# A change to a kernel

A Trainium2 kernel in raw Bass. Each change is traced through the code before it is run; then its result is given, and at the end why.

## The inputs

From the reference program:

~~~python
D_MODEL = 1024
BATCH = 1
SEQ = 512
DEPTH = 2
N_A_LAYERS = DEPTH // 2
N_B_LAYERS = DEPTH - N_A_LAYERS
EPS = 1e-6
A_HEADS = 8
A_DK = 128
A_DV = 256
A_QK_W = A_HEADS * A_DK
A_V_W = A_HEADS * A_DV
A_CONV_CH = 2 * A_QK_W + A_V_W
A_IN_W = A_CONV_CH + A_V_W + 2 * A_HEADS
CONV_W = 4
CHUNK = 64
B_Q_HEADS = 32
B_KV_HEADS = 4
B_GROUP = B_Q_HEADS // B_KV_HEADS
B_HD = 64
B_W = B_Q_HEADS * B_HD
B_KV_W = B_KV_HEADS * B_HD
WINDOW = 128
BLOCK = 128
N_BUCKETS = 32
MAX_DIST = 128
N_MIXERS = 2
POOL_WINDOWS = (2, 4, 8, 16)
N_POOL_GROUPS = len(POOL_WINDOWS)
POOL_GROUP_DIM = D_MODEL // N_POOL_GROUPS
CONV_KERNEL = 31
D_FF = ((8 * D_MODEL // 3 + 255) // 256) * 256
RMS_EPS = 1e-6
LN_EPS = 1e-5
FFN_RESIDUAL_WEIGHT = 0.5
N_POOL_LAYERS = len(range(0, DEPTH, N_MIXERS))
N_CONV_LAYERS = len(range(1, DEPTH, N_MIXERS))
_drawn_inputs = setup_inputs
def setup_inputs(seed=0):
    out = dict(first_inputs(seed))
    for name, value in second_inputs(seed + 1).items():
        if name != "x":
            out[name + "_2"] = value
    return out
def setup_inputs(seed=0):
    import zlib
    import numpy as np
    out = dict(_drawn_inputs(seed))
    spreads = {}
    factors = {'a_norm': 2.756,
     'a_o_gain': 4.891,
     'kv_norm': 8.0,
     'k_gain': 8.0,
     'b_norm': 8.0,
     'b_q_gain': 8.0,
     'b_sinks': 64.0,
     'pool_b_2': 200.0,
     'conv_b_pw1_2': 200.0,
     'conv_b_dw_2': 200.0,
     'conv_ln_b_2': 200.0,
     'conv_b_pw2_2': 200.0,
     'norm_g_2': 8.0,
     'ffn_w_in_2': 4.272,
     'ffn_w_out_2': 4.262,
     'pool_w_2': 2.956,
     'pool_scale_2': 32.184,
     'conv_w_pw1_2': 35.339,
     'conv_w_dw_2': 35.662,
     'conv_ln_g_2': 64.0,
     'conv_w_pw2_2': 26.998}
    for name, (base, spread) in spreads.items():
        noise = np.random.default_rng([zlib.crc32(name.encode()), seed]).standard_normal(out[name].shape)
        drawn = base * np.exp(spread * noise) if base else spread * noise
        out[name] = __import__('jax').numpy.asarray(drawn.astype(out[name].dtype))
    for name, factor in factors.items():
        out[name] = (out[name] * factor).astype(out[name].dtype)
    return out
~~~

## The kernel

This version passes the check below. Parts that the changes do not touch are left out, as marked.

~~~python
import math
from contextlib import ExitStack
import numpy as np
import concourse.bass as bass
from concourse import mybir
F32 = mybir.dt.float32
F32R = mybir.dt.float32r
ACT = mybir.ActivationFunctionType
ALU = mybir.AluOpType
P = 128
D = 1024
T = 512
KC = D // P
TC = T // P
A_HEADS, A_DK, A_DV, TAPS = 8, 128, 256, 4
A_QK_W, A_V_W = A_HEADS * A_DK, A_HEADS * A_DV
A_Z0 = 2 * A_QK_W + A_V_W
A_AB0 = A_Z0 + A_V_W
A_PAIRS = A_HEADS // 2
# ... lines 20 to 30 left out
POOL_PAD = 8
LEVELS = 5
BK = 32
TILE = 2048
# ... lines 35 to 41 stand in the diff
TILES = A_TILES + "II" + B_TILES
T_KV = len(A_TILES)
T_B = T_KV + 2
T_FF = [len(TILES)]
TILES += FF_TILES
T_POOL = len(TILES)
TILES += "P"
T_FF.append(len(TILES))
TILES += FF_TILES
T_FF.append(len(TILES))
TILES += FF_TILES
T_PW1 = len(TILES)
TILES += "I" * 8
T_PW2 = len(TILES)
# ... lines 56 to 71 stand in the diff
    def __init__(self, sem, names):
        self.sem, self.names = sem, names
        self.n, self.pos, self.next = len(names), {x: k for k, x in enumerate(names)}, 0
        assert len(self.pos) == self.n
# ... lines 76 to 83 left out
    def wait(self, eng, name, i=0):
        eng.wait_ge(self.sem, i * self.n + (self.n + self.pos[name] + 1))
    def before(self, eng, name, i=0):
# ... lines 87 to 110 left out
def build(nc, x, a_norm, a_w_in, a_conv, a_A_log, a_dt_bias, a_o_gain, a_w_out, kv_norm, w_kv,
# ... lines 112 to 115 left out
    with ctx:
        def sb(name, shape, dt=F32, into=ctx):
            return into.enter_context(nc.sbuf_tensor(name, shape, dt))
        def sem(name):
            return ctx.enter_context(nc.semaphore(name))
        xT = sb("xT", [P, KC, T])
# ... lines 122 to 126 left out
        a_hi = sb("a_hi", [P, 2, 2, T], F32R)
        a_lo = sb("a_lo", [P, 2, 2, T], F32R)
# ... lines 129 to 159 left out
        with ExitStack() as s:
# ... lines 161 to 177 left out
            z_gate = sb("z_gate", [P, 4, T], into=s)
# ... lines 179 to 228 left out
        ps = ctx.enter_context(nc.psum_tensor("ps", [P, 8, T], F32))
# ... lines 230 to 232 left out
        chunk_done = sem("chunk_done")
        in_free = sem("in_free")
        out_free = sem("out_free")
        pair_ready = sem("pair_ready")
        a_hi_ready = sem("a_hi_ready")
# ... lines 238 to 264 left out
        def cols256(w, c):
            return w[:, c].rearrange("(k p) n -> p k n", p=P)
        def rows256(w, r):
            return w[r, :].rearrange("(k p) n -> p k n", p=P)
        def load(sp, t, src, i=None, period=0):
            sp.wait_ge(lo_done, at(lambda u: u - 2 + SPLIT_CREDIT + 1, t, i, period))
            n = 1024 if len(src.shape) == 3 and src.shape[1] == 2 else 256
            dst = w_raw[:, t % 2].rearrange("p (k n) -> p k n", n=n)
            sp.dma_start(dst, src).then_inc(raw_loaded[t % 2], 16)
        def round_tile(act, t, i=None, period=0):
            act.wait_ge(raw_loaded[t % 2], at(lambda u: 16 * (u // 2 + 1), t, i, period))
            if t >= 2 or i is not None:
                act.wait_ge(chunk_done, at(lambda u: chunks_before(u - 1) + CHUNK_CREDIT, t, i, period))
            nc.scalar.activation(w_hi[:, t % 2], w_raw[:, t % 2], ACT.Copy).then_inc(hi_done, 1)
        def split_tile(dve, t, i=None, period=0):
            dve.wait_ge(hi_done, at(lambda u: u + 1, t, i, period))
            nc.vector.tensor_tensor(w_lo[:, t % 2], w_raw[:, t % 2], w_hi[:, t % 2].bitcast(F32),
                                    ALU.subtract).then_inc(lo_done, 1)
        def arriving(pe, h_from, wh, wl, banks, read=None, behind={}):
            for k in range(KC):
                pe.wait_ge(h_ready, h_from + k + 1)
                for c in range(2):
                    w, dst = slice(k * 256 + c * P, k * 256 + c * P + P), ps[:, banks[c]]
# ... lines 288 to 290 left out
                    if k == KC - 1:
                        ins.then_inc(chunk_done, 1)
# ... lines 293 to 296 left out
        def products(dst, terms):
            for k, (wh, wl, xh, xl) in enumerate(terms):
                last = k == len(terms) - 1
# ... lines 300 to 303 left out
        def pe_tile(pe, t, i=None, period=0, h_from=None, all_free=False, between=None, read=None, behind={}):
            kind, slot = TILES[t], t % 2
            pe.wait_ge(lo_done, at(lambda u: u + 1 + SPLIT_CREDIT, t, i, period))
            wh, wl = w_hi[:, slot], w_lo[:, slot]
            if kind == "I":
                bank = 2 * ((in_before(t) // 2) % 2)
                pe.wait_ge(in_free, at(in_before, t, i, period) + (IN_CREDIT if all_free else IN_CREDIT - 2))
                if h_from is not None:
                    arriving(pe, h_from, wh, wl, (bank, bank + 1), read, behind)
                    return
                for c in range(2):
                    terms = []
                    for k in range(KC):
                        w = slice(k * 256 + c * P, k * 256 + c * P + P)
                        terms.append((wh[:, w], wl[:, w], h_hi[:, k], h_lo[:, k]))
                    products(ps[:, bank + c], terms).then_inc(chunk_done, 1)
                    if c == 0 and between is not None:
                        between()
            else:
                pe.wait_ge(pair_ready, at(lambda u: pairs_before(u) + 1, t, i, period))
                buf = pairs_before(t) % 2
                for n in range(8):
                    pe.wait_ge(out_free, at(out_before, t, i, period) + (n - 4 + OUT_CREDIT + 1))
                    terms = []
                    for k in range(2):
                        w = slice(k * D + n * P, k * D + n * P + P)
                        terms.append((wh[:, w], wl[:, w], a_hi[:, buf, k], a_lo[:, buf, k]))
                    products(ps[:, 4 + n % 4], terms).then_inc(chunk_done, 1)
        def add_chunks(dve, t, ns, i=None, period=0, scale=1.0, bias=None, stat=None):
            for n in ns:
                dve.wait_ge(chunk_done, at(chunks_before, t, i, period) + (n + 1 + CHUNK_CREDIT))
# ... lines 335 to 342 left out
        def wait_chunk(eng, t, c, i=None, period=0):
            eng.wait_ge(chunk_done, at(chunks_before, t, i, period) + (c + 1 + CHUNK_CREDIT))
        def out_added(eng, t, n):
            eng.wait_ge(out_free, out_before(t) + n + 1 + OUT_CREDIT)
        def in_all_free(eng, t, i=None, period=0):
            eng.wait_ge(in_free, at(in_before, t, i, period) + IN_CREDIT)
        def out_all_free(eng, t, i=None, period=0):
            eng.wait_ge(out_free, at(out_before, t, i, period) + OUT_CREDIT)
        def act_squares(act, m, ready, src=None):
            for n in range(KC):
# ... lines 353 to 359 left out
                nc.scalar.activation(n_sq[:, n % 2], (xT if src is None else src)[:, n], ACT.Square).then_inc(sq_ready, 1)
# ... lines 361 to 375 left out
        def act_root(act, m, e=0, bank=6):
# ... lines 377 to 380 left out
            nc.scalar.activation(tok[:, 0:4], ps[:, bank, 0:4], ACT.Sqrt, bias=eps[:, e:e + 1],
                                 scale=1.0 / D).then_inc(root_ready, 1)
        def dve_sum(dve, m, n):
# ... lines 384 to 386 left out
            nc.vector.tensor_tensor(n_sum[:], n_sq[:, 0] if n == 1 else n_sum[:], n_sq[:, n % 2],
                                    ALU.add).then_inc(sum_ready, 2 if n == 1 else 1)
# ... lines 389 to 403 left out
        def dve_rstd(dve, m, copied=False, meanwhile=None):
            dve.wait_ge(sq_ready, 8 * m + 8)
            dve.wait_ge(sum_ready, 7 * m + 7)
            nc.vector.tensor_tensor(n_sum[:], n_sum[:], n_sq[:, (KC - 1) % 2], ALU.add).then_inc(total_ready, 1)
# ... lines 408 to 433 left out
        def act_h(act, q, after={}):
            for n in range(KC):
                act.wait_ge(hf_ready, 8 * SCALED.index(q) + n + 1)
                nc.scalar.activation(h_hi[:, n], n_h[:, n % 2], ACT.Copy).then_inc(h_hi_ready, 1)
                if n in after:
                    after[n]()
        def act_gained(act, m, q, t, gain, last=None):
            for n in range(KC):
                out_added(act, t, n)
                nc.scalar.activation(h_hi[:, n], xT[:, n], ACT.Copy, scale=col(*gain(n))).then_inc(h_hi_ready, 1)
# ... lines 444 to 449 left out
                nc.scalar.activation(n_sq[:, n % 2], xT[:, n], ACT.Square).then_inc(sq_ready, 1)
# ... lines 451 to 470 left out
        NA = len(A_BODY)
        heads = (0, 1)
        lv = range(1, LEVELS)
        ROWS = [slice(BK * n, BK * n + BK) for n in range(4)]
        gates_dve = Marks(sem("gates_dve"), ["z", "pos", "u", "um1", "lost", "rinv", "corr", "l2",
                                             "sp", "g", "ncum", "neg", "be"])
        gates_act = Marks(sem("gates_act"), ["abc", "beta", "abs", "exp", "ln", "alog", "grow", "brow", "cum", "kdec", "last"])
# ... lines 478 to 495 left out
        a_dve = Marks(sem("a_dve"), [f"nrm{c}" for c in (2, 3, 0, 1)]
# ... lines 497 to 502 left out
                      + [f"gt{a}{d}" for a in heads for d in range(2)])
        a_gp = Marks(sem("a_gp"), [f"msk{a}" for a in heads] + ["zero"] + [f"osum{a}" for a in heads])
        QKV = range(8)
# ... lines 506 to 516 stand in the diff
            gates_pe.done("abT", products(ps[0:16, 6], [(wab_hi[:, k], wab_lo[:, k], h_hi[:, k], h_lo[:, k])
                                                        for k in range(KC)]))
            fill(4)
            gates_act.wait(pe, "abc")
# ... lines 521 to 536 left out
        def act_gates(act):
            g = gate
            gates_pe.wait(act, "abT")
            gates_act.done("abc", nc.scalar.activation(masked[0:16, 0], ps[0:16, 6], ACT.Copy))
# ... lines 541 to 562 left out
        def dve_gates(dve):
# ... lines 564 to 583 left out
            gates_dve.done("l2", v.tensor_tensor(g["t1"][:], g["t1"][:], g["t2"][:], ALU.add))
            gates_dve.wait(dve, "l2")
            gates_dve.done("sp", v.tensor_tensor(g["t1"][:], g["t1"][:], g["t3"][:], ALU.add))
            gates_dve.wait(dve, "sp")
            gates_act.wait(dve, "alog")
            gates_dve.done("g", v.scalar_tensor_tensor(g["g"][:], g["t1"][:], -1.0, wide(a_neg), ALU.mult, ALU.mult))
        def dve_decays(dve):
# ... lines 591 to 596 left out
            gates_dve.done("neg", v.tensor_tensor(g["t3"][:], tot, g["neg_cum"][:], ALU.add))
# ... lines 598 to 601 left out
        def gate_col(name, i, a):
            return gate[name][:, :, bass.ds(i * 2 + a, 1)]
        def pe_filler(pe, tiles, i=None, period=0, h_from=None):
            def parts():
                for u in tiles:
                    pe.wait_ge(lo_done, at(lambda w: w + 1 + SPLIT_CREDIT, u, i, period))
                    wh, wl = w_hi[:, u % 2], w_lo[:, u % 2]
                    if h_from is not None and u == tiles[0]:
                        pe.wait_ge(in_free, in_before(u) + IN_CREDIT - 2)
                        arriving(pe, h_from, wh, wl, (0, 1))
# ... lines 612 to 617 stand in the diff
                            w, dst = slice(k * 256 + c * P, k * 256 + c * P + P), ps[:, c]
                            nc.tensor.matmul(dst, wh[:, w], h_hi[:, k], start=k == 0, stop=False)
                            nc.tensor.matmul(dst, wh[:, w], h_lo[:, k], start=False, stop=False)
                            ins = nc.tensor.matmul(dst, wl[:, w], h_hi[:, k], start=False, stop=k == KC - 1)
                            if k == KC - 1:
                                ins.then_inc(chunk_done, 1)
                            yield
            left = parts()
            def emit(n=None):
                while n is None or n > 0:
                    if next(left, left) is left:
                        break
                    n = None if n is None else n - 1
            return emit
# ... lines 632 to 637 left out
        def pe_a_first(pe):
            n = pe_filler(pe, range(4), h_from=0)
# ... lines 640 to 642 left out
            pe_cumulate(pe)
            n()
        def pe_a(pe, i):
            mm, tr = nc.tensor.matmul, nc.tensor.transpose
# ... lines 647 to 654 stand in the diff
                a_pe.done(f"ss{c}", mm(ps[:, (6, 7, 4, 5)[c]], ones[:], square[:, c], start=True, stop=True))
            fill(8)
            for a in heads:
# ... lines 658 to 671 left out
            fill(1 if last_pair(i) else 2)
# ... lines 673 to 680 left out
            ahead = 1 if last_pair(i) else 3
            for l in lv:
                fill(ahead)
# ... lines 684 to 713 left out
            fill(ahead + 1)
            a_dve.wait(pe, "U5", i)
            a_act.wait(pe, "blocks", i)
            lo, hi = slice(0, 2 * BK), slice(2 * BK, P)
# ... lines 718 to 721 left out
            fill(ahead)
# ... lines 723 to 734 left out
            for c in range(TC):
                for a in heads:
                    b = ps[:, 4 + a, 0:A_DV]
                    if c:
                        a_dve.wait(pe, f"S{c - 1}{a}", i)
                        a_act.wait(pe, f"nw{a}", i)
                    ins = mm(b, v(inv_T, a, c), v_beta[:, a, c], start=True, stop=c == 0)
# ... lines 742 to 748 stand in the diff
                        a_act.wait(pe, "nw1", i)
                    for d in range(2):
                        b = pb((2, 3, 6, 7)[2 * a + d], c)
                        if c:
                            mm(b, state[:, a, d * P:d * P + P], v(qn, a, c), start=True, stop=False)
                        ins = mm(b, v_new[:, a, d * P:d * P + P], v(qk_T, a, c), start=c == 0, stop=True)
                    a_pe.done(f"o{c}{a}", ins)
                if c < TC - 1:
# ... lines 757 to 764 stand in the diff
                    mm(ps[:, 4 + a], ones[:], square[:, 2 * a], start=True, stop=False)
                    ins = mm(ps[:, 4 + a], ones[:], square[:, 2 * a + 1], start=False, stop=True)
                else:
                    a_gp.wait(pe, f"osum{a}", i)
# ... lines 769 to 776 stand in the diff
            else:
                t, r, period = a_tile_at(2 + c // 2, i)
                wait_chunk(act, t, c % 2, r, period)
            if c >= 2:
                n_dve.wait(act, f"cv{c - 2}{TAPS - 1}", i)
            elif not isinstance(i, int):
                n_dve.before(act, f"cv{c + 6}{TAPS - 1}", i)
            nc.scalar.activation(conv_in[:, c % 2, TAPS - 1:], ps[:, c % 2], ACT.Copy).then_inc(in_free, 1)
# ... lines 785 to 787 left out
        def act_a_first(act):
            n_act.begin(act, n_act.n)
            round_tile(act, 1)
            for c in (0, 1):
                act_take_q(act, c, -1)
            round_tile(act, 2)
# ... lines 794 to 796 left out
            round_tile(act, 3)
# ... lines 798 to 802 left out
            round_tile(act, 4)
            for c in (2, 3):
                act_silu(act, c, -1)
            for c in (6, 7):
# ... lines 807 to 813 stand in the diff
                fn(z_gate[:, c], ps[:, c % 2], ACT.Silu).then_inc(in_free, 1)
            def take(c):
# ... lines 816 to 829 stand in the diff
                a_act.done(f"ln{c}", fn(square[:, c], ps[:, (6, 7, 4, 5)[c]], ACT.Ln, bias=eps[:, e:e + 1], scale=scale))
            for c in (2, 3, 0, 1):
                a_act.wait(act, f"ln{c}", i)
                a_act.done(f"rs{c}", fn(square[:, c], square[:, c], ACT.Exp, scale=-0.5))
            act.wait_ge(gate_loaded, i * 32 + 32)
            for a in heads:
                a_act.done(f"eg{a}", fn(expg[:, a], g_wide[:, a], ACT.Exp))
            for a in heads:
                a_gp.wait(act, f"msk{a}", i)
                for c in range(TC):
                    ins = fn(decay[:, a, c * P:c * P + P], masked[:, a, c * P:c * P + P], ACT.Exp,
                             bias=gate["neg_cum"][:, c, bass.ds(i * 2 + a, 1)])
                a_act.done(f"d{a}", ins)
# ... lines 843 to 854 stand in the diff
            a_dve.wait(act, "T4", i)
            for n in range(2):
                ins = fn(pairs_of(hinv[ROWS[n]], 64)[:, :, n * BK:n * BK + BK], pairs_of(binv[ROWS[n]], BK), ACT.Copy)
            a_act.done("blocks", ins)
            for n, r in enumerate(ROWS):
                ins = fn(tiles_of(inv_T[r], n), pairs_of(binv_T[r], BK), ACT.Copy)
            a_act.done("dg", ins)
            take(1)
            rounded(4)
            for a in heads:
                a_pe.wait(act, f"nw{a}", i)
                a_act.done(f"nw{a}", fn(neg_wT[:, a], ps[:, 2 + a], ACT.Copy, scale=-1.0))
            for c in range(TC):
                for a in heads:
                    a_pe.wait(act, f"vn{c}{a}", i)
                    if c:
                        a_pe.wait(act, f"sn{c - 1}{a}", i)
                    a_act.done(f"vn{c}{a}", fn(v_new[:, a], ps[:, 4 + a, 0:A_DV], ACT.Copy))
# ... lines 873 to 880 stand in the diff
                a_pe.wait(act, f"o{TC - 1}{a}", i)
                for d in range(2):
                    a_act.done(f"os{a}{d}", fn(square[:, 2 * a + d], ps[:, (2, 3, 6, 7)[2 * a + d]], ACT.Square))
            take(4)
            for a in heads:
                a_pe.wait(act, f"os{a}", i)
                a_act.done(f"oln{a}", fn(square[:, 2 * a + 1], ps[:, 4 + a], ACT.Ln, bias=eps[:, 0:1], scale=1.0 / A_DV))
            for a in heads:
# ... lines 889 to 909 stand in the diff
                dve.wait_ge(a_hi_ready, at(lambda u: 2 * pairs_before(u), t, i, period) + (d + 1))
                ins = nc.vector.tensor_tensor(a_lo[:, buf, d], src[:, d], a_hi[:, buf, d].bitcast(F32), ALU.subtract)
            ins.then_inc(pair_ready, 1)
        def dve_tap(dve, c, j, i, n=None):
            v = nc.vector
            if j == 0:
                if n is None:
                    t, r, period = a_tile_at(2 + c // 2, i)
                else:
                    t, r, period = c // 2, None, 0
                dve.wait_ge(in_free, at(in_before, t, r, period) + (2 + IN_CREDIT))
            w = (0, 8)[c == 2] if c < 4 else 16 + c - 4
            step = 2 if c < 4 else 4
            for u in range(2):
                src = conv_in[:, u, j:j + T]
                row = PARAMS["a_conv"] + j * 32 + w + u
                tap = cols[:, row:row + 1] if n is not None else cols[:, bass.ds(i * step + (row + step), 1)]
                dst = qkv[:, c + u]
                if j == 0:
                    ins = v.tensor_scalar(dst, src, tap, None, ALU.mult)
                else:
                    n_dve.wait(dve, f"cv{c + u}{j - 1}", i)
                    ins = v.scalar_tensor_tensor(dst, src, tap, dst, ALU.mult, ALU.add)
                n_dve.done(f"cv{c + u}{j}", ins)
        def dve_a_first(dve):
            def convolved(c):
                for j in range(TAPS):
                    dve_tap(dve, c, j, -1, 0)
            n_dve.begin(dve, n_dve.n)
            split_tile(dve, 1)
            dve.wait_ge(conv_pad, 1)
            convolved(0)
            split_tile(dve, 2)
            dve_gates(dve)
            convolved(2)
            split_tile(dve, 3)
            dve_decays(dve)
            dve_relative(dve)
            convolved(4)
            split_tile(dve, 4)
# ... lines 950 to 967 stand in the diff
                dst = qn[:, c] if c < 2 else qkv[:, c]
                a_dve.done(f"nrm{c}", v.scalar_tensor_tensor(dst, qkv[:, c], 1.0 / A_DK if c < 2 else 0.125, square[:, c],
                                                             ALU.mult, ALU.mult))
# ... lines 971 to 1005 left out
            for l in lv:
# ... lines 1007 to 1010 left out
                elif l == 2:
                    keys(1)
                else:
                    values(l - 3)
                a_pe.wait(dve, f"X{l}", i)
                a_dve.done(f"U{l}", v.tensor_tensor(binv_T, binv_T, ps[:, 5, 0:8 * BK], ALU.subtract))
# ... lines 1017 to 1027 stand in the diff
            for n in (0, 2):
# ... lines 1029 to 1040 stand in the diff
                    if c == 0:
                        ins = v.tensor_copy(state[:, a], ps[:, 4 + a, A_DV:])
                    else:
# ... lines 1044 to 1051 stand in the diff
                t, r, period = a_tile_at(a, i)
                for d in range(2):
                    dve.wait_ge(in_free, at(in_before, t, r, period) + (d + 1 + IN_CREDIT))
                    a_act.wait(dve, f"os{a}{d}", i)
# ... lines 1056 to 1071 stand in the diff
            split(7)
            if last:
                add_chunks(dve, t, range(4, 8), r, period)
                split_tile(dve, T_KV)
# ... lines 1076 to 1086 left out
            split_tile(dve, 4 + NA, i, NA)
# ... lines 1088 to 1154 left out
        def act_kv(act):
            fn = nc.scalar.activation
            round_tile(act, T_B)
            for c in range(2):
                act.wait_ge(in_free, in_before(T_KV) + c + 1 + IN_CREDIT)
# ... lines 1160 to 1183 left out
        def dve_kv(dve):
# ... lines 1185 to 1192 left out
            def taken(c):
                wait_chunk(dve, T_KV + c // 2, c % 2)
                v.tensor_tensor(kvf[:, c], ps[:, c], n_rstd[:], ALU.mult).then_inc(in_free, 1)
# ... lines 1196 to 1236 left out
        def pe_b(pe, j, pp):
            mm, tr = nc.tensor.matmul, nc.tensor.transpose
            m = lambda name, ins: b_pe.done(f"{name}{pp}", ins)
            last = last_step(j, pp)
            fill = (lambda n: None) if last else pe_filler(pe, (T_B + 2 + 3 * pp, T_B + 3 + 3 * pp), j, NB)
            def scores(b):
# ... lines 1243 to 1248 left out
                else:
                    b_dve.wait(pe, f"add{b - 1}{pp}", j)
# ... lines 1251 to 1307 left out
        def act_q_take(act, c, t, i, j, pp):
            wait_chunk(act, t, c, i, NB)
            q_act.done(f"sq{c}{pp}", nc.scalar.activation(q_sq[:, c], ps[:, c], ACT.Square))
            nc.scalar.activation(q_cur[:, 1 - pp, c], ps[:, c], ACT.Copy).then_inc(in_free, 1)
        def act_z_take(act, c, t, i, pp):
            wait_chunk(act, t, c, i, NB)
            nc.scalar.activation(zb_gate[:, 1 - pp, c], ps[:, c], ACT.Silu).then_inc(in_free, 1)
# ... lines 1315 to 1330 left out
        def act_b(act, j, pp):
            fn = nc.scalar.activation
            t = T_B + 2 + 3 * pp
            last = last_step(j, pp)
# ... lines 1335 to 1361 left out
            def operand():
                for c in range(2):
                    b_dve.wait(act, f"gt{c}{pp}", j)
                    fn(a_hi[:, pp, c], zb_gate[:, pp, c], ACT.Copy).then_inc(a_hi_ready, 1)
# ... lines 1366 to 1380 left out
        def dve_b(dve, j, pp):
            v = nc.vector
            t = T_B + 2 + 3 * pp
            last = last_step(j, pp)
# ... lines 1385 to 1461 left out
        def ff_silu(act, t, c, i=None):
            act.wait_ge(in_free, at(in_before, t, i, 6) + (c + 1 + IN_CREDIT))
# ... lines 1464 to 1473 left out
        def ff_round(act, f, t, i=None):
            for c in range(2):
                act.wait_ge(in_free, at(in_before, t, i, 6) + (c + 3 + IN_CREDIT))
                buf = a_buf(f, t)
                nc.scalar.activation(a_hi[:, buf, c], f_hid[:, c], ACT.Copy).then_inc(a_hi_ready, 1)
# ... lines 1479 to 1502 left out
        def ff_scale(dve, t, c, i=None):
            wait_chunk(dve, t, c, i, 6)
            nc.vector.tensor_tensor(f_gate[:, c], ps[:, c], n_rstd[:], ALU.mult).then_inc(in_free, 1)
        def ff_product(dve, f, t, s, i=None):
            n = pairs_before(a_tile(f, t))
            dve.wait_ge(pair_ready, n if i is None else i * 2 + n)
            for c in range(2):
                wait_chunk(dve, t + 1, c, i, 6)
                dve.wait_ge(f_gated, f_count(f, s, c, i))
                nc.vector.tensor_tensor(f_hid[:, c], f_gate[:, c], ps[:, 2 + c], ALU.mult).then_inc(in_free, 1)
        def ff_pair(dve, f, t, i=None):
            u = a_tile(f, t)
            base, buf = pairs_before(u), pairs_before(u) % 2
            for d in range(2):
                n = 2 * base + d + 1
                dve.wait_ge(a_hi_ready, n if i is None else i * 4 + n)
                ins = nc.vector.tensor_tensor(a_lo[:, buf, d], f_hid[:, d], a_hi[:, buf, d].bitcast(F32), ALU.subtract)
            ins.then_inc(pair_ready, 1)
# ... lines 1521 to 1557 left out
        def gp_pool_consts(pool):
# ... lines 1559 to 1566 left out
            for g in range(4):
# ... lines 1568 to 1570 left out
                for x in [*range(w // 2), *range(T - w // 2 + 1, T)]:
                    count = min(x + w // 2, T) - max(x - w // 2, 0)
# ... lines 1573 to 1589 left out
        def pe_pool(pe, q):
            mm = nc.tensor.matmul
            wh, wl = w_hi[:, T_POOL % 2], w_lo[:, T_POOL % 2]
# ... lines 1593 to 1604 left out
            def pooled(g):
                pe.wait_ge(pool_g_out, (1, 3, 3, 4)[g])
                for n in (2 * g, 2 * g + 1):
                    pe.wait_ge(out_free, out_before(T_POOL) + (n - 4 + OUT_CREDIT + 1))
                    dst = ps[:, 4 + n % 4]
# ... lines 1610 to 1620 left out
                    ins.then_inc(chunk_done, 1)
# ... lines 1622 to 1642 left out
        def act_pool(act, q):
            act_root(act, POOL_STAT, bank=4)
            for g in range(4):
                act_pool_out(act, g)
                for n in (2 * g, 2 * g + 1):
                    act.wait_ge(pool_step, 1)
                    act.wait_ge(h_ready, 8 * q + n + 1)
                    nc.scalar.activation(xT[:, n], xT[:, n], ACT.Identity, bias=pool_bs[:, n:n + 1]).then_inc(pool_biased, 1)
        def dve_pool(dve, q, gain):
# ... lines 1652 to 1656 left out
            def add(n):
                wait_chunk(dve, T_POOL, n)
                dve.wait_ge(pool_biased, n + 1)
                v.scalar_tensor_tensor(xT[:, n], ps[:, 4 + n % 4], col("pool_scale", n), xT[:, n], ALU.mult,
                                       ALU.add).then_inc(out_free, 1)
# ... lines 1662 to 1678 left out
        def pe_taps(pe, i=None):
            pe.wait_ge(taps_added, KC if i is None else i * 2 + 2)
            for c in range(2):
                pe.wait_ge(diag_ready, KC - 1 + c if i is None else i * 2 + (1 + c))
                pe.wait_ge(glu_moved[c], KC // 2 * GLU_MOVES if i is None else i * GLU_MOVES + GLU_MOVES)
# ... lines 1684 to 1688 left out
        def pe_conv(pe, m, q):
            for k in range(NC):
                pe_tile(pe, T_PW1 + k, h_from=8 * q if k == 0 else None)
            with pe.Fori(0, KC // 2 - 1) as i:
                t = T_PW1 + NC
                pe_tile(pe, t, i, NC, between=lambda: pe.wait_ge(in_free, at(in_before, t, i, NC) + IN_CREDIT))
# ... lines 1695 to 1727 left out
        def gp_shifted(pool, i, c):
            pool.wait_ge(in_free, at(in_before, T_PW1, i, NC) + (2 * c + 2 + IN_CREDIT))
            pool.dma_start(glu_scratch[bass.ds(i * 2 + c, 1)].rearrange("o p t -> p (o t)"),
                           glu[:, bass.ds(i * 2 + c, 1)].rearrange("p o t -> p (o t)")).then_inc(glu_stored, 16)
# ... lines 1732 to 1735 left out
        def act_glu(act, base, i=None):
# ... lines 1737 to 1739 left out
            for c in range(2):
                wait_chunk(act, t + 1, c, i, NC)
                act.wait_ge(in_free, at(in_before, t, i, NC) + (2 * c - 2 + IN_CREDIT))
# ... lines 1743 to 1745 left out
        def act_conv(act, m):
# ... lines 1747 to 1751 left out
            nc.scalar.activation(n_rb[:], ps[:, 6], ACT.Ln, bias=eps[:, 3:4], scale=1.0 / D).then_inc(ln_logs, 1)
# ... lines 1753 to 1758 left out
            def rounded(n):
                ln_act.wait(act, f"s{n}")
                buf = pairs_before(T_PW2 + n // 2) % 2
                nc.scalar.activation(a_hi[:, buf, n % 2], dw_y[:, n], ACT.Copy).then_inc(a_hi_ready, 1)
# ... lines 1763 to 1777 left out
        def dve_glu(dve, base, i=None):
            v, t = nc.vector, T_PW1 + base
            for c in range(2):
                n = base + c
                wait_chunk(dve, t, c, i, NC)
                dve.wait_ge(glu_act, n + 1 if i is None else i * 2 + (n + 1))
# ... lines 1784 to 1786 left out
                v.scalar_tensor_tensor(g[:, :, DW_PAD:DW_PAD + T], src, bias, glu_s[:, c:c + 1], ALU.add,
                                       ALU.mult).then_inc(in_free, 2)
        def dve_taps(dve, i=None, t=None):
# ... lines 1790 to 1792 left out
            dve.wait_ge(in_free, in_before(T_PW2) + IN_CREDIT if i is None else at(in_before, T_PW1 + NC, i, NC) + IN_CREDIT)
# ... lines 1794 to 1796 left out
            for j in range(PE_TAPS, DW):
                if t is not None and j == (PE_TAPS + DW) // 2:
                    split_tile(dve, t + 1, i, NC)
                for c in range(2):
# ... lines 1801 to 1806 left out
                    else:
                        done = 2 * (j - PE_TAPS) + c - 1
                        dve.wait_ge(dw_step, before * DW_STEPS + done if i is None else i * DW_STEPS + done)
                        ins = v.scalar_tensor_tensor(y, src, tap, y, ALU.mult, ALU.add)
                    ins.then_inc(dw_step, 1)
        def dve_taps_add(dve, i=None):
            for c in range(2):
# ... lines 1814 to 1816 left out
                dve.wait_ge(dw_step, before * DW_STEPS + done if i is None else i * DW_STEPS + done)
                dve.wait_ge(taps_done, KC + c + 1 if i is None else i * 2 + (c + 3))
                nc.vector.tensor_tensor(y, y, ps[:, 4 + c:5 + c, :], ALU.add).then_inc(taps_added, 1)
# ... lines 1820 to 1856 left out
        def sp_setup(sp):
            for q in range(TC):
                sp.dma_start(x_tok[:, q], x[0, q * P:q * P + P, :]).then_inc(x_loaded, 16)
            sp.wait_ge(rows_clear, 1)
# ... lines 1861 to 1863 left out
        def act_loads(act):
            ld = lambda dst, src: act.dma_start(dst, src).then_inc(small_loaded, 16)
# ... lines 1866 to 1982 left out
        def pe_setup(pe):
            pe.sem_inc(chunk_done, CHUNK_CREDIT)
# ... lines 1985 to 1996 left out
        def act_setup(act):
            act.sem_inc(in_free, IN_CREDIT)
        wab_round, wab_ready = sem("wab_round"), sem("wab_ready")
        def dve_setup(dve):
# ... lines 2001 to 2003 left out
            for k in range(KC):
                dve.wait_ge(setup_pe, k + 1)
                v.tensor_copy(xT[:, k], ps[:, 2 + k % 6]).then_inc(x_ready, 1)
# ... lines 2007 to 2036 left out
        def act_output(act):
            for q in range(0, TC, 2):
                act.wait_ge(y_pe, q + 1)
                nc.scalar.activation(y_tok[:, q], ps[:, 2 * q:2 * q + 2].rearrange("p k t -> p (k t)"),
                                     ACT.Copy).then_inc(y_act, 1)
# ... lines 2042 to 2048 left out
        def sp_output(sp):
            for q in range(TC):
                sp.wait_ge((y_act, y_ready)[q % 2], q // 2 + 1)
                sp.dma_start(out[0, q * P:q * P + P, :], y_tok[:, q]).then_inc(out_stored, 16)
            sp.wait_ge(out_stored, 16 * TC)
        FF_W = [(0, 0), (0, 1), (1, 0), (1, 1)]
        T_A_END, T_B_END = T_KV, T_FF[0]
# ... lines 2056 to 2063 left out
        def _(sp):
            sp_setup(sp)
            wi = a_w_in[0]
            for k, c in enumerate((0, A_QK_W, 2 * A_QK_W, 2 * A_QK_W + 256)):
# ... lines 2068 to 2082 stand in the diff
                load(sp, T_KV + k, cols256(w_kv, slice(256 * k, 256 * k + 256)))
            for k, c in enumerate((0, B_W)):
                load(sp, T_B + k, cols256(b_w_in[0], slice(c, c + 256)))
            def b_step(j, pp):
                t = T_B + 2 + 3 * pp
                for k, c in enumerate((0, B_W)):
                    load(sp, t + k, cols256(b_w_in[0], bass.ds(j * 512 + (256 * (pp + 1) + c), 256)), j, NB)
                load(sp, t + 2, rows256(b_w_out[0], bass.ds(j * 512 + 256 * pp, 256)), j, NB)
            with sp.Fori(0, B_KV - 1) as j:
# ... lines 2092 to 2094 left out
            load(sp, T_FF[0] - 1, rows256(b_w_out[0], slice(B_W - 256, B_W)))
            def ff(f):
                t, (l, k) = T_FF[f], FF_W[f]
                w_in, w_out = ffn_w_in[l, k], ffn_w_out[l, k]
                load(sp, t, cols256(w_in, slice(0, 256)))
                load(sp, t + 1, cols256(w_in, slice(FF, FF + 256)))
                with sp.Fori(0, FF_STEPS // 2) as i:
                    for r in range(2):
                        u = t + 2 + 3 * r
                        load(sp, u, cols256(w_in, bass.ds(i * 512 + 256 * (r + 1), 256)), i, 6)
                        load(sp, u + 1, cols256(w_in, bass.ds(i * 512 + (FF + 256 * (r + 1)), 256)), i, 6)
                        load(sp, u + 2, rows256(w_out, bass.ds(i * 512 + 256 * r, 256)), i, 6)
                load(sp, end_of(f), rows256(w_out, slice(FF - 256, FF)))
            ff(0)
            load(sp, T_POOL, pool_w[0].rearrange("g (k p) n -> p (g k) n", p=P))
# ... lines 2110 to 2152 left out
        def _(act):
# ... lines 2154 to 2157 left out
            nc.scalar.activation(wab_hi[:], wab_raw[:], ACT.Copy).then_inc(wab_round, 1)
# ... lines 2159 to 2196 left out
        def _(dve):
# ... lines 2198 to 2208 left out
            gates_act.wait(dve, "last")
# ... lines 2210 to 2279 left out
~~~

## The check

Each version is built for the chip and then run in the instruction-level simulator with its race detector on. The run must end, and the outputs must be finite and agree with the reference within bounds. A version can fail by a data race, a semaphore race, a deadlock, NaN or inf, wrong values, a read of memory that it has not written, or a refusal by the build. The simulator fills memory that was never written with NaN and refuses most reads of bytes that still belong to an earlier tile.

## Change 1, to the kernel above

~~~diff
--- before.py
+++ after.py
@@ -35,7 +35,7 @@
 MASKED = -1e30
 EPS, LN_EPS = 1e-6, 1e-5
 A_BODY = "IIIIIIOO"
-A_TILES = "IIII" + A_BODY * (A_PAIRS - 1) + "IIOO"
+A_TILES = "IIII" + A_BODY * (A_PAIRS - 2) + "IIIIII" + "IIFFOO"
 B_STEPS = B_HEADS // 4
 B_TILES = "II" + "IIO" * (B_STEPS - 1) + "O"
 FF_TILES = "II" + "IIO" * (FF_STEPS - 1) + "O"
@@ -56,16 +56,16 @@
 TILES += "O" * 4
 T_FF.append(len(TILES))
 TILES += FF_TILES
-CHUNKS = {"I": 2, "O": 8, "P": 8}
+CHUNKS = {"I": 2, "O": 8, "F": 8, "P": 8}
 CHUNK_CREDIT, SPLIT_CREDIT, IN_CREDIT, OUT_CREDIT = 1, 2, 4, 8
 def chunks_before(t):
     return sum(CHUNKS[k] for k in TILES[:t])
 def in_before(t):
-    return 2 * TILES[:t].count("I")
+    return 2 * TILES[:t].count("I") + 8 * TILES[:t].count("F")
 def out_before(t):
     return 8 * (TILES[:t].count("O") + TILES[:t].count("P"))
 def pairs_before(t):
-    return TILES[:t].count("O")
+    return TILES[:t].count("O") + TILES[:t].count("F")
 def at(f, t, i, period):
     return f(t) if i is None else i * (f(t + period) - f(t)) + f(t)
 class Marks:
@@ -506,11 +506,13 @@
         n_act = Marks(sem("n_act"), [f"silu{c}" for c in QKV])
         n_dve = Marks(sem("n_dve"), [f"cv{c + u}{j}" for c in QKV[::2] for j in range(TAPS) for u in range(2)])
         def a_tile_at(k, i):
-            if isinstance(i, int) and i == A_PAIRS - 1 and k >= 6:
-                return T_KV - 8 + k, None, 0
-            return 4 + k, i, NA
+            if k >= 6 and i >= A_PAIRS - 2:
+                return T_KV - 4 + 2 * (i - (A_PAIRS - 2)) + k - 6, None, 0
+            return 4 + NA * i + k - (2 if i == A_PAIRS - 1 else 0), None, 0
         def last_pair(i):
-            return isinstance(i, int) and i == A_PAIRS - 1
+            return i == A_PAIRS - 1
+        def held_pair(i):
+            return i == A_PAIRS - 2
         def pe_gates(pe, fill):
             pe.wait_ge(h_ready, 8)
             pe.wait_ge(small_loaded, SMALL)
@@ -612,6 +614,20 @@
                         for _ in range(2 * KC):
                             yield
                         continue
+                    if TILES[u] == "F":
+                        pe.wait_ge(pair_ready, pairs_before(u) + 1)
+                        buf = pairs_before(u) % 2
+                        for n in range(8):
+                            pe.wait_ge(in_free, in_before(u) + (n - 1 + IN_CREDIT))
+                            for k in range(2):
+                                w, dst = slice(k * D + n * P, k * D + n * P + P), ps[:, n % 2]
+                                nc.tensor.matmul(dst, wh[:, w], a_hi[:, buf, k], start=k == 0, stop=False)
+                                nc.tensor.matmul(dst, wh[:, w], a_lo[:, buf, k], start=False, stop=False)
+                                ins = nc.tensor.matmul(dst, wl[:, w], a_hi[:, buf, k], start=False, stop=k == 1)
+                                if k == 1:
+                                    ins.then_inc(chunk_done, 1)
+                                yield
+                        continue
                     for c in range(2):
                         pe.wait_ge(in_free, at(in_before, u, i, period) + (c - 1 + IN_CREDIT))
                         for k in range(KC):
@@ -647,8 +663,8 @@
             v = lambda t, a, c: t[:, a, c * P:c * P + P]
             pb = lambda b, c: ps[:, b, c * P:c * P + P]
             k0, r, period = a_tile_at(0, i)
-            fill = pe_filler(pe, range(k0, k0 + (2 if last_pair(i) else 6)), r, period)
-            fill(4)
+            fill = pe_filler(pe, range(k0, k0 + (4 if last_pair(i) else 6)), r, period)
+            fill(20 if last_pair(i) else 4)
             out_all_free(pe, *a_tile_at(0, i))
             for c in (2, 3, 0, 1):
                 a_act.wait(pe, f"sq{c}", i)
@@ -742,7 +758,7 @@
                     if c:
                         ins = mm(b, v(neg_wT, a, c), state[:, a], start=False, stop=True)
                     a_pe.done(f"vn{c}{a}", ins)
-                fill(1 if last_pair(i) else 2)
+                fill(ahead - 1 if ahead > 1 else 1)
                 for a in heads:
                     a_act.wait(pe, f"vn{c}{a}", i)
                     if c == 0:
@@ -757,8 +773,8 @@
                     for a in heads:
                         ins = mm(ps[:, 4 + a, A_DV:2 * A_DV], v(k_dec, a, c), v_new[:, a], start=True, stop=True)
                         a_pe.done(f"sn{c}{a}", ins)
-                fill(1 if last_pair(i) else 2)
-            fill(6)
+                fill(ahead - 1 if ahead > 1 else 1)
+            fill(3 if last_pair(i) else 6)
             for a in heads:
                 if last_pair(i):
                     a_act.wait(pe, f"os{a}1", i)
@@ -769,8 +785,9 @@
                     ins = mm(ps[:, 4 + a], ones[:], square[:, 2 * a], start=True, stop=True)
                 a_pe.done(f"os{a}", ins)
             fill()
-            for k in (6, 7):
-                pe_tile(pe, *a_tile_at(k, i))
+            if not held_pair(i):
+                for k in (6, 7):
+                    pe_tile(pe, *a_tile_at(k, i))
         def act_take_q(act, c, i):
             if isinstance(i, int) and i < 0:
                 wait_chunk(act, c // 2, c % 2)
@@ -807,7 +824,7 @@
                 act_take_q(act, c, -1)
         def act_a(act, i):
             fn = nc.scalar.activation
-            last = last_pair(i)
+            last, held = last_pair(i), held_pair(i)
             def take_z(c):
                 t, r, period = a_tile_at(c // 2, i)
                 wait_chunk(act, t, c % 2, r, period)
@@ -816,14 +833,24 @@
                 if not last:
                     act_take_q(act, c, i)
             def rounded(k):
-                if not last or k <= 1:
+                if last:
+                    k = {1: None, 2: 2, 3: 3, 4: None, 5: 4, 6: 5, 7: None}[k]
+                    if k is not None:
+                        round_tile(act, T_KV - 6 + k)
+                elif held and k >= 6:
+                    if k == 6:
+                        round_tile(act, *a_tile_at(0, i + 1))
+                else:
                     round_tile(act, *a_tile_at(k, i))
-                elif k in (2, 5):
-                    round_tile(act, T_KV - 2 if k == 2 else T_KV - 1)
+            if last:
+                act.wait_ge(pair_ready, pairs_before(T_KV - 4) + 1)
+                take_z(0)
             for c in (2, 3, 0, 1):
                 n_act.before(act, f"silu{c}", i)
                 a_act.done(f"sq{c}", fn(square[:, c], qkv[:, c], ACT.Square))
-            rounded(1)
+            if last:
+                take_z(1)
+            rounded(2 if last else 1)
             for c in (2, 3, 0, 1):
                 a_pe.wait(act, f"ss{c}", i)
                 e, scale = (1, 1.0 / A_DK) if c < 2 else (2, 1.0 / 64)
@@ -843,12 +870,14 @@
             for c in range(4, 8):
                 n_dve.before(act, f"cv{c}{TAPS - 1}", i)
                 n_act.done(f"silu{c}", fn(qkv[:, c], qkv[:, c], ACT.Silu))
-            take_z(0)
-            take_z(1)
-            rounded(2)
+            if last:
+                act.wait_ge(pair_ready, pairs_before(T_KV - 4) + 2)
+            else:
+                take_z(0)
+                take_z(1)
+                rounded(2)
             take_z(2)
-            if not last:
-                take_z(3)
+            take_z(3)
             rounded(3)
             take(0)
             a_gp.wait(act, "zero", i)
@@ -873,8 +902,6 @@
                 if c == 0:
                     take(2)
                 elif c == 2:
-                    if last:
-                        take_z(3)
                     take(3)
                     rounded(5)
             for a in heads:
@@ -889,21 +916,29 @@
                 a_act.wait(act, f"oln{a}", i)
                 a_act.done(f"ors{a}", fn(square[:, 2 * a + 1], square[:, 2 * a + 1], ACT.Exp, scale=-0.5))
             take(5)
-            rounded(6)
-            for a in heads:
-                for d in range(2):
-                    a_dve.wait(act, f"gt{a}{d}", i)
-                    fn(a_hi[:, a, d], z_gate[:, 2 * a + d], ACT.Copy).then_inc(a_hi_ready, 1)
+            if not last:
+                rounded(6)
+            def operands():
+                for a in heads:
+                    if last:
+                        wait_chunk(act, T_KV - 4 + a, 7)
+                    for d in range(2):
+                        a_dve.wait(act, f"gt{a}{d}", i)
+                        fn(a_hi[:, a, d], z_gate[:, 2 * a + d], ACT.Copy).then_inc(a_hi_ready, 1)
+            if not held:
+                operands()
             if not last:
                 for c in range(4):
                     act_silu(act, c, i)
-            rounded(7)
+            rounded(6 if last else 7)
             take(6)
             take(7)
+            if held:
+                operands()
             if last:
                 round_tile(act, T_KV)
             else:
-                round_tile(act, 4 + NA, i, NA)
+                round_tile(act, *a_tile_at(1 if held else 0, i + 1))
         def dve_pair(dve, t, src, i=None, period=0):
             buf = pairs_before(t) % 2
             for d in range(2):
@@ -950,18 +985,29 @@
             convolved(6)
         def dve_a(dve, i):
             v = nc.vector
-            last = last_pair(i)
+            last, held = last_pair(i), held_pair(i)
             def convolved(c):
                 if not last:
                     for j in range(TAPS):
                         dve_tap(dve, c, j, i)
             def split(k):
-                if not last or k <= 1:
+                if last:
+                    k = {1: None, 2: 2, 3: 3, 4: None, 5: 4, 6: 5, 7: None}[k]
+                    if k is not None:
+                        split_tile(dve, T_KV - 6 + k)
+                elif held and k >= 6:
+                    if k == 6:
+                        split_tile(dve, *a_tile_at(0, i + 1))
+                else:
                     split_tile(dve, *a_tile_at(k, i))
-                elif k in (2, 5):
-                    split_tile(dve, T_KV - 2 if k == 2 else T_KV - 1)
+            def held_adds(n):
+                if last and n >= 0:
+                    t = T_KV - 4 + n // 8
+                    wait_chunk(dve, t, n % 8)
+                    dve.wait_ge(in_free, in_before(t) + n % 8 + IN_CREDIT)
+                    v.tensor_tensor(xT[:, n % 8], xT[:, n % 8], ps[:, n % 2], ALU.add).then_inc(in_free, 1)
             a_pe.before(dve, "o31", i)
-            split(1)
+            split(2 if last else 1)
             mask8 = lambda l, r=slice(0, P): block_mask[r, l:l + 1, :].to_broadcast([r.stop - r.start, 8, BK])
             for c in (2, 3, 0, 1):
                 a_act.wait(dve, f"rs{c}", i)
@@ -1017,11 +1063,14 @@
                 turned(l)
                 if l == 1:
                     keys(0)
-                elif l == 2:
+                elif l == 2 and not last:
                     split(2)
-            split(3)
+                held_adds(l - 2)
+            if not last:
+                split(3)
             a_pe.wait(dve, "A5", i)
             a_dve.done("P5", v.tensor_copy(bprod, ps[:, 4, 0:8 * BK]))
+            held_adds(3)
             a_pe.wait(dve, "X5", i)
             a_gp.wait(dve, "zero", i)
             v.tensor_scalar(pairs_of(hinv[ROWS[1]], 64)[:, :, 0:BK], pairs_of(ps[ROWS[1], 5, 8 * BK:16 * BK], BK), -1.0, None, ALU.mult)
@@ -1029,12 +1078,17 @@
                 ins = v.tensor_scalar(tiles_of(inv_T[ROWS[n]], n + 1), pairs_of(ps[ROWS[n], 5, 0:8 * BK], BK), -1.0, None,
                                       ALU.mult)
             a_dve.done("U5", ins)
+            held_adds(4)
             lo, hi = slice(0, 2 * BK), slice(2 * BK, P)
             a_pe.wait(dve, "A6", i)
             a_dve.done("P6", v.tensor_copy(hprod[hi], ps[hi, 4]))
+            held_adds(5)
             a_pe.wait(dve, "X6", i)
             a_dve.done("U6", v.tensor_scalar(tiles_of(inv_T[lo], 2, 64), pairs_of(ps[lo, 5], 64), -1.0, None, ALU.mult))
             convolved(0)
+            if last:
+                split(3)
+            held_adds(6)
             for c in range(TC - 1):
                 for a in heads:
                     a_pe.wait(dve, f"sn{c}{a}", i)
@@ -1044,8 +1098,10 @@
                         decayed = gate["last"][:, c, bass.ds(i * 2 + a, 1)]
                         ins = v.scalar_tensor_tensor(state[:, a], state[:, a], decayed, ps[:, 4 + a, A_DV:], ALU.mult, ALU.add)
                     a_dve.done(f"S{c}{a}", ins)
+                held_adds(7 + c)
                 if c == 0:
                     split(4)
+            held_adds(10)
             convolved(2)
             split(5)
             for a in heads:
@@ -1056,16 +1112,30 @@
                     a_dve.done(f"og{a}{d}", v.scalar_tensor_tensor(
                         o_out[:, 2 * a + d], ps[:, (2, 3, 6, 7)[2 * a + d]], col("o_gain", d), z_gate[:, 2 * a + d],
                         ALU.mult, ALU.mult))
+            for j in (11, 12, 13):
+                held_adds(j)
             for a in heads:
                 a_act.wait(dve, f"ors{a}", i)
                 for d in range(2):
                     c = 2 * a + d
                     a_dve.wait(dve, f"og{a}{d}", i)
                     a_dve.done(f"gt{a}{d}", v.tensor_tensor(z_gate[:, c], o_out[:, c], square[:, 2 * a + 1], ALU.mult))
-            split(6)
+            if not last:
+                split(6)
+            if held:
+                convolved(4)
+                convolved(6)
             for a in heads:
                 t, r, period = a_tile_at(6 + a, i)
                 dve_pair(dve, t, z_gate[:, 2 * a:2 * a + 2], r, period)
+                if a == 0:
+                    held_adds(14)
+                    held_adds(15)
+            if held:
+                split_tile(dve, *a_tile_at(1, i + 1))
+                return
+            if last:
+                split(6)
             convolved(4)
             t, r, period = a_tile_at(6, i)
             add_chunks(dve, t, range(0, 4), r, period)
@@ -2068,15 +2138,16 @@
                 load(sp, k, cols256(wi, slice(c, c + 256)))
             def a_loads(i):
                 for k in range(2):
-                    load(sp, 4 + k, cols256(wi, bass.ds(i * 512 + (A_Z0 + 256 * k), 256)), i, NA)
+                    load(sp, a_tile_at(k, i)[0], cols256(wi, bass.ds(i * 512 + (A_Z0 + 256 * k), 256)))
                 if not last_pair(i):
                     for k, c in enumerate((256, A_QK_W + 256)):
                         load(sp, 6 + k, cols256(wi, bass.ds(i * 256 + c, 256)), i, NA)
                     for k in range(2):
                         load(sp, 8 + k, cols256(wi, bass.ds(i * 512 + (2 * A_QK_W + 512 + 256 * k), 256)), i, NA)
-                for k in range(2):
-                    t, r, period = a_tile_at(6 + k, i)
-                    load(sp, t, rows256(a_w_out[0], bass.ds(i * 512 + 256 * k, 256)), r, period)
+                for u in {A_PAIRS - 2: (), A_PAIRS - 1: (i - 1, i)}.get(i, (i,)):
+                    for k in range(2):
+                        t, r, period = a_tile_at(6 + k, u)
+                        load(sp, t, rows256(a_w_out[0], bass.ds(u * 512 + 256 * k, 256)), r, period)
             for i in range(A_PAIRS):
                 a_loads(i)
             for k in range(2):
~~~

### Trace

**Step 1, hunks in order.**
- Tile table: A_PAIRS = 4, so A_TILES = 4 + 16 + 6 + 6 = 32 and T_KV stays 32. Pair 2 owns 20–25, pair 3 owns 26,27 (I), 28,29 (F), 30,31 (O).
- Counts: F gives 8 chunks and 8 in_free counts, one pair and no out count.
- `a_tile_at`, `held_pair`: new indices.
- `pe_filler`: F branch on ps banks 0,1 with a_hi, a_lo, pair_ready, in_free, chunk_done.
- `pe_a`: filler over four tiles, `fill(20 ...)`, fill(3), and no O tiles for pair 2.
- `act_a`: z takes, rounds and operands move (z_gate, a_hi, in_free).
- `dve_a`: `held_adds` into xT, splits moved, early return for pair 2.
- SP loads: rows of pair 2 load in pair 3.

**Step 2, indices.** For k>=6, i=2 gives 28,29 and i=3 gives 30,31. For k<6, i=2 gives 20..25 and i=3 gives 4+24-2 = 26,27. Pair 2's loads keep `load(sp, 6 + k, ..., i, NA)`: 6+16 = 22, then 24; parity is kept. Pair 3 loads 26,27, then u=2 to 28,29 and u=3 to 30,31, with rows `u * 512`. Load order equals tile order.

in_before(28) = 48, in_before(T_KV) = 64, and 64//2 is even, so T_KV still takes banks 0,1. out_before(26) = out_before(30) = 32. pairs_before(28) = 4 (buf 0), (30) = 6 (buf 0). The counts agree.

**Step 3, weight slots in pairs 2 and 3.** ACT rounds 26 by `rounded(6)`, 27 by `a_tile_at(1 if held else 0, i + 1)`, then 28, 29, 30, 31 by the map 2,3,4,5 added to T_KV-6, then 32. DVE splits in the same order: 26 by `split(6)`, 27 before `return`, then 28, 29, 30, 31, T_KV. Each round waits for tile u-2's chunks. Round 30 waits for all of 28, round 31 for all of 29. No slot is overwritten while PE reads it.

**Step 4, is z_gate overwritten before pair 2's operands are split?** Pair 2's operands remain in z_gate until `dve_pair`. Pair 3's take_z(0), take_z(1) follow `act.wait_ge(pair_ready, pairs_before(T_KV - 4) + 1)`, that is 5, given by the last subtract for head 0. take_z(2) and take_z(3) follow the wait for 6, head 1. Both halves are protected.

**Step 5, a_hi and a_lo reuse.** Tile 30 uses buf 0 again. ACT waits `wait_chunk(act, T_KV - 4 + a, 7)` before writing a_hi, so F28 or F29 has been fully multiplied. DVE writes a_lo only after a_hi_ready, which follows that wait.

**Step 6, end of pair 2.** Could moving `operands()` behind takes 6 and 7 make a cycle? DVE does gt, split(26), convolved(4), convolved(6), then dve_pair. Split 26 needs ACT's round 26, which precedes the takes. take(6) needs cv4's last tap, from convolved(4), whose inputs come from takes 4 and 5 made earlier. convolved(6) needs takes 6,7; operands then need only gt. dve_pair needs operands, round 27 comes next on ACT, split 27 next on DVE. PE's final `fill()` needs no later item. No cycle.

**Step 7, start of pair 3.** fill(20) runs tile 26 (16 yields) and four yields of 27. Tile 27 chunk 0 needs in_free in_before(27)+3: take_z(0), which ACT does before the squares. fill(8) reaches 28 yields and needs take_z(1), placed before the logs PE feeds. Split 28 waits on round 28, which needs tile 26 only. Progress holds.

**Step 8, the shared in_free and F banks.** `held_adds` waits `in_before(t) + n % 8 + IN_CREDIT`, meaning every earlier increment has landed, ACT's four z takes included. ACT and DVE increments thus do not interleave over a threshold. PE writes chunk n after in_before + n + 3, so chunk n-2 is freed and its bank is idle. The DVE add takes one PSUM and one SBUF input, fp32, which is legal; the Trainium skill's PSUM page allows one PSUM tensor input on that engine.

The skill's Vector page warns that same-engine read-after-write needs a semaphore: xT[:, n] from add n is reread by add n+8, and the in_free wait covers it. Tile 30's add of xT[6], xT[7] after held_adds(14), (15): PE's chunks 6 and 7 wait on out_free raised by DVE adds issued later, then chunk_done returns. Ordered.

**Step 9, can `held_adds` deadlock against the fill budget?** Chunk n of the F stream is complete at yield 34+2n; it starts at yield 33+2n and needs held_adds(n-2). Printed fills before the level loop total 20+8+1 = 29. DVE calls held_adds(0) at the end of level 2, when 34 yields must become possible without DVE advancing. With only the printed `fill(ahead)` per level, the fills through level 4 come to at most 33 and the engines would stick. But lines 684–713, between that fill and `fill(ahead + 1)`, are left out, and may hold further fills; lines 723–734 likewise. The printed lines do not decide that count.

**Step 10, testing the later counts.** Let Y be yields before the TC loop. held_adds(6) needs 46 before S0; PE has made Y+2 when it waits for S0, so Y>=44. held_adds(7), needing 48, stands before S1 with Y+4; held_adds(8), needing 50, stands before S2 with Y+6: each again gives Y>=44. held_adds(10) needs 54 while Y+8+3 are available before os. ACT's `rounded(5)` at c=2 needs tile 28 complete, 48 = Y+4.

Three fills a level would give 29+12+2+1 = 44. Then held_adds(0) has at least 35 against 34, (1) has at least 38 against 36, (2) has at least 41 against 38, and (3), (4), (5) meet at least 43, 43, 44 against 40, 42, 44. The third fill of level 4 starts chunk 4 and needs held_adds(2), which follows `turned(4)`; whether PE issues X4, for which DVE waits first, before that fill is unseen. The schedule fits one plausible reading with almost no slack.

**Step 11, tail of pair 3.** held_adds(11..13) stand before gt; PE's `fill()` follows the os products and needs at most held_adds(13) for chunk 15. held_adds(14), (15) follow dve_pair for head 0, whose operands need chunk 7 of tile 28. Head 1's need chunk 15, already possible. Round 31 then needs tile 29 complete. PE tile 30 waits pair_ready 7. No cycle.

**Step 12, weighing.** No printed line shows a race, a stale read, a wrong index or an illegal operand. The remaining fault would be a hang between `held_adds` and PE's fills, if the unseen fills are too few or badly placed. The riskiest new access is DVE's read of banks 0,1 into xT, closed by `wait_chunk(dve, t, n % 8)`, `dve.wait_ge(in_free, in_before(t) + n % 8 + IN_CREDIT)` and the matching PE wait. The forecast is a pass, with deadlock the main alternative.

Verdict before the run: it passes the check (chance of passing: 66 in 100).

### Result

The version passed the check. It also gave the right result on a Trainium2 chip.

## Why change 1 passed

A near version deadlocked:

~~~text
DeadlockException: Deadlock detected!
simulate(): machine quiescent with 19 timeline(s) still parked — deadlock:
  core 0 I-123: parked on SemWait { wait: SyncWait { sync_type: semaphore, id: 103, ant_name: Some("lo_done"), wait_mode: sem_ge_imm, wait_value: Some(29), wait_reg: None }, receive_overhead_ns: 0 }
  core 0 I-1709: parked on SemWait { wait: SyncWait { sync_type: semaphore, id: 100, ant_name: Some("raw_loaded0"), wait_mode: sem_ge_imm, wait_value: Some(224), wait_reg: None }, receive_overhead_ns: 4 }
[cut]
~~~

From that version to this one:

~~~diff
--- before.py
+++ after.py
@@ -2139,5 +2139,5 @@
             def a_loads(i):
                 for k in range(2):
-                    load(sp, 4 + k, cols256(wi, bass.ds(i * 512 + (A_Z0 + 256 * k), 256)), i, NA)
+                    load(sp, a_tile_at(k, i)[0], cols256(wi, bass.ds(i * 512 + (A_Z0 + 256 * k), 256)))
                 if not last_pair(i):
                     for k, c in enumerate((256, A_QK_W + 256)):
~~~

The place that the near version shows broken is the load index of the last pair. Tiles now shift there: `A_TILES` gives that pair 26 and 27, while the old affine form `load(sp, 4 + k, ..., i, NA)` still counts eight tiles per pair. `at` then evaluates tile 4 + 3·8 = 28 for k = 0.

`load` waits for `lo_done` at `u - 2 + SPLIT_CREDIT + 1`, so 29 instead of 27. With the credit of 2, tiles 0 to 25 give only 28; the 29th count is the split of tile 26, the very tile whose load is parked. Parity is equal (slot 0), so nothing but the wait differs.

The near run shows exactly this: I-123 parked on `lo_done` 29, and I-1709 on `raw_loaded0` 224. From `16 * (u // 2 + 1)`, 224 is the round of tile 26, while the even tiles 0 to 24 supply 13 · 16 = 208. The message and the code together pin the cycle.

The passing line `load(sp, a_tile_at(k, i)[0], ...)` uses `4 + NA * i + k - (2 if i == A_PAIRS - 1 else 0)`, giving 26 and 27. Pairs 0 to 2 get the same index from both forms. The rule comes from the code: a wait's target must be reachable without the work behind it.

The trace in hindsight. Step 2 decided the case: it gives "26,27" as the tiles that the last pair loads first, where the near version waited as for 28 and 29 with the order of the loads unchanged, though it did not name the line or the wait values. The recounted sums in steps 2, 7 and 11 agree with the code.

Steps 9 and 10 rested on left-out lines; "Three fills a level" was a guess. The pass settles that PE's fills suffice in the simulator, without confirming that exact count: with only the printed ones, at most 33 yields through level 4 would face a need of 34. The chip run also gave the right result. Step 12 named the `held_adds` read as riskiest; no run shown tests it broken.

To carry over. When a change makes one trip of a regular tile sequence shorter, recompute every affine tile index for that trip and for the trips behind it. Check that each load's semaphore target counts only tiles before it, even when slot parity is unchanged.
